# A change to a kernel

A Trainium2 kernel in Tile. Each change is traced through the code before it is run; then its result is given, and at the end why.

## The inputs

From the reference program:

~~~python
D_MODEL = 1024
BATCH = 1
SEQ = 512
DEPTH = 1
CHUNK = 64
EPS = 1e-6
A_HEADS = 8
A_HEAD_DIM = 64
A_WIDTH = A_HEADS * A_HEAD_DIM
A_LEFT_CHUNKS = 8
A_MAX_REL = 128
B_HEADS = 8
B_KEY_DIM = 64
B_VAL_DIM = 64
B_KWIDTH = B_HEADS * B_KEY_DIM
B_VWIDTH = B_HEADS * B_VAL_DIM
C_HEADS = 8
C_Q_RANK = 256
C_KV_RANK = 128
C_NOPE = 64
C_ROPE = 32
C_V = 64
C_WIDTH = C_HEADS * C_V
C_QBLOCK = 128
ROPE_BASE = 10000.0
N_BRANCH = 3
BRANCH_WIDTH = 512
D_FF = 4 * D_MODEL
IN_SPLIT_SIZES = (A_WIDTH, A_WIDTH, A_WIDTH,
                  B_KWIDTH, B_KWIDTH, B_VWIDTH, B_VWIDTH,
                  C_Q_RANK, C_KV_RANK, C_ROPE,
                  N_BRANCH * D_MODEL)
IN_COLS = sum(IN_SPLIT_SIZES)
DEPTH_2 = 2
Q_BLOCK = 128
N_MIXERS = 2
SB_HEADS = 16
SB_HEAD_DIM = D_MODEL // SB_HEADS
DIFF_HEADS = 8
DIFF_HEAD_DIM = D_MODEL // (2 * DIFF_HEADS)
DIFF_V_DIM = 2 * DIFF_HEAD_DIM
ROPE_THETA = 500000.0
ROT_DIM = DIFF_HEAD_DIM // 4
D_FF_2 = -(-8 * D_MODEL // (3 * 256)) * 256
def setup_inputs(seed=0):
    out = dict(first_inputs(seed))
    for name, value in second_inputs(seed + 1).items():
        if name != "x":
            out[name + "_2"] = value
    return out
def setup_inputs(seed=0):
    import zlib
    import numpy as np
    out = dict(_drawn_inputs(seed))
    spreads = {}
    factors = {'rel_bias': 3.809,
     'mla_q_norm_g': 8.0,
     'mla_kv_norm_g': 7.627,
     'attn_norm_2': 3.023,
     'q_norm_2': 8.0,
     'k_norm_2': 8.0,
     'lambda_q1_2': 4.648,
     'lambda_k1_2': 3.596,
     'lambda_q2_2': 3.644,
     'lambda_k2_2': 8.0,
     'sub_norm_2': 28.834,
     'ffn_norm_2': 3.21}
    for name, (base, spread) in spreads.items():
        noise = np.random.default_rng([zlib.crc32(name.encode()), seed]).standard_normal(out[name].shape)
        drawn = base * np.exp(spread * noise) if base else spread * noise
        out[name] = __import__('jax').numpy.asarray(drawn.astype(out[name].dtype))
    for name, factor in factors.items():
        out[name] = (out[name] * factor).astype(out[name].dtype)
    return out
~~~

## The kernel

This version passes the check below. Parts that the changes do not touch are left out, as marked.

~~~python
import math
from collections import deque
from contextlib import ExitStack
import concourse.bass as bass
import concourse.tile as tile
from concourse import mybir
from concourse.masks import make_identity
from concourse._compat import with_exitstack
F32 = mybir.dt.float32
F32R = mybir.dt.float32r
I32 = mybir.dt.int32
U8 = mybir.dt.uint8
AF = mybir.ActivationFunctionType
ALU = mybir.AluOpType
AX = mybir.AxisListType
PSUM = bass.MemoryType.PSUM
P = 128
T = 512
NT = T // P
D = 1024
# ... lines 21 to 26 stand in the diff
C_ALL, GATES = 3584, 4000
MLA_FREQ = [float(10000.0 ** (-(2 * i) / 32.0)) for i in range(16)]
DIF_FREQ = [float(500000.0 ** (-(2 * i) / 16.0)) for i in range(8)]
NF = 24
LAM_INIT = 0.8 - 0.6 * math.exp(-0.3)
V_MIX, V_FFN, V_FIN, V_AT2, V_FF2, V_MQ, V_MKV, V_LB, V_HG, V_SUB = 0, 8, 16, 24, 40, 56, 58, 59, 63, 64
NV = 65
def _parts(value, bits, n):
    out, rest = [], value
    for _ in range(n - 1):
        m, e = math.frexp(rest)
        p = math.ldexp(round(m * (1 << bits)), e - bits)
        out.append(p)
        rest -= p
    out.append(rest)
    return out
class Mla:
    def __init__(self):
        self.cts, self.cT, self.qT, self.krT, self.ss = [], [], {}, None, None
class Weave:
# ... lines 47 to 51 left out
    def add(self, name, gen, after=()):
        self.fillers.append((name, gen, set(after)))
# ... lines 54 to 70 left out
        todo, live = deque(chains), []
# ... lines 72 to 95 left out
def pe_f32(cols):
    return cols * 4 / 2400.0
# ... lines 98 to 119 left out
):
    nc = tc.nc
    const = ctx.enter_context(tc.tile_pool(name="const", reuse_waits="tile", bufs=1))
    wp = ctx.enter_context(tc.tile_pool(name="wp", reuse_waits="tile", bufs=3))
    xp = ctx.enter_context(tc.tile_pool(name="xp", reuse_waits="tile", bufs=1))
    hp = ctx.enter_context(tc.tile_pool(name="hp", reuse_waits="tile", bufs=NK))
    nrm = ctx.enter_context(tc.tile_pool(name="nrm", reuse_waits="tile", bufs=1))
    ps_g = ctx.enter_context(tc.tile_pool(name="ps_g", reuse_waits="tile", bufs=4, space=PSUM))
    ps_s = ctx.enter_context(tc.tile_pool(name="ps_s", reuse_waits="tile", bufs=2, space=PSUM))
    ps_t = ctx.enter_context(tc.tile_pool(name="ps_t", reuse_waits="tile", bufs=2, space=PSUM))
    def f32(ap):
        return ap.bitcast(F32)
    def psum_g():
        return ps_g.tile([P, 512], F32, tag="g", name="g")
    def psum_s():
        return ps_s.tile([P, 512], F32, tag="s", name="s")
    def psum_t():
        return ps_t.tile([P, 512], F32, tag="t", name="t")
    vec = const.tile([P, NV], F32, name="vec")
    nc.sync.dma_start(vec, vecs)
    ident = const.tile([P, P], F32, name="ident")
    make_identity(nc, ident)
    ones = const.tile([P, P], F32, name="ones")
# ... lines 143 to 150 left out
    def load_w(aps, kt, cols):
        n = kt * cols
        raw = wp.tile([P, 1024], F32, tag="wr", name="wr", bufs=2)
        h = wp.tile([P, 1024], F32R, tag="wh", name="wh")
# ... lines 155 to 161 left out
        eng = lo_engine.pop(0)
# ... lines 163 to 171 left out
        nc.tensor.matmul(ps, lh, rh, start=start, stop=False)
        nc.tensor.matmul(ps, lh, rl, start=False, stop=False)
        last_mm[0] = nc.tensor.matmul(ps, ll, rh, start=False, stop=stop).ins
    def ws_gemm(w, k0, nk, c0, xs, cols=P, m=P, sub=None):
        ps = psum_g()
# ... lines 177 to 186 left out
    def xs_gemm(w, c0, cols, xs, chunks=None, before=None):
        pss = [psum_g() for _ in range(NT)]
        k0 = 0
# ... lines 190 to 201 left out
    def ws_steps(w, k0, nk, c0, xs, use, bank=psum_g):
        ps = bank()
# ... lines 204 to 214 left out
    def out_parts(w, k0, k1, ys, after=None):
        n = k1 - k0
        nm = max(i for i in (1, 2, 4, 8) if i * n <= 8)
        def steps(m0):
            wh, wl = load_w([(wview(w, k0, n, m0 * P, nm * P), n)], n, nm * P)
            for m in range(m0, m0 + nm):
                c = slice((m - m0) * P, (m - m0 + 1) * P)
                ps = psum_g()
                for k in range(n):
                    yh, yl = ys[k0 + k]
                    mm3(ps, wh[:, k, c], wl[:, k, c], yh, yl, k == 0, k == n - 1)
                nc.vector.tensor_tensor(x[m], ps, x[m], op=ALU.add)
                if after is not None:
                    after(m)
                yield n * 0.65, 0.5
        return [steps(m0) for m0 in range(0, NK, nm)]
# ... lines 231 to 233 left out
        for k0 in range(0, NK, kc):
# ... lines 235 to 243 left out
    def split(pool, src, scale, tag, one_tag=False):
        h = pool.tile([P, T], F32R, tag=tag if one_tag else tag + "h", name=tag + "h")
        l = pool.tile([P, T], F32R, tag=tag if one_tag else tag + "l", name=tag + "l")
        if scale is None:
            nc.scalar.activation(h, src, AF.Copy)
            nc.vector.tensor_tensor(l, src, f32(h), op=ALU.subtract)
        else:
            nc.scalar.activation(h, src, AF.Copy, scale=scale)
            nc.vector.scalar_tensor_tensor(l, src, scale, f32(h), op0=ALU.mult, op1=ALU.subtract)
        return h, l
    x = [xp.tile([P, T], F32, tag=f"x{k}", name=f"x{k}") for k in range(NK)]
    class Norm:
        def __init__(self, pool, bufs=1):
            self.acc = None
            self.pool, self.bufs, self.n = pool, bufs, 0
        def add(self, src, scale=None):
            sq = self.pool.tile([P, T], F32, tag="sq", name="sq", bufs=2)
            if scale is None:
                nc.scalar.activation(sq, src, AF.Square)
            else:
                nc.scalar.activation(sq, src, AF.Square, scale=scale)
            if self.acc is None:
                self.acc = self.pool.tile([P, T], F32, tag="acc", name="acc", bufs=self.bufs)
                nc.gpsimd.tensor_copy(self.acc, sq)
            else:
                self.n += 1
                (nc.vector if self.n == NK - 1 else nc.gpsimd).tensor_tensor(self.acc, self.acc, sq, op=ALU.add)
        def mean(self):
            ps = psum_t()
            for t in range(NT):
                nc.tensor.matmul(ps[:, t:t + 1], self.acc[:, t * P:(t + 1) * P], ones[:, 0:1],
# ... lines 275 to 278 left out
    def rsqrt_small(v, n, scale=1.0):
        w = nrm.tile([P, 3, 32], F32, tag="r", name="r", bufs=4)
        a, y, u = w[:, 0, :n], w[:, 1, :n], w[:, 2, :n]
# ... lines 282 to 291 stand in the diff
        for t in range(NT):
            nc.vector.tensor_scalar(dg[:, t, :], ident, rt[:, t:t + 1], None, op0=ALU.mult)
        ps = psum_t()
        nc.tensor.matmul(ps, ones, dg.rearrange("p t q -> p (t q)"), start=True, stop=True)
        rb = (keep or nrm).tile([P, T], F32, tag="rb", name="rb", bufs=1)
        nc.scalar.activation(rb, ps, AF.Copy)
        return rb
    def prepare(k, gcol, norm, sq_scale=None, extra=None):
        hl = split(hp, x[k], vec[:, gcol + k:gcol + k + 1], "x")
        norm.add(x[k], sq_scale)
        return hl
    def residual(w, k0, nk, ys, after):
        for m in range(NK):
# ... lines 305 to 310 stand in the diff
        return tiles
    def softmax(sp, src, n, e=None):
        nm = sp.tile([P, 1], F32, tag="nm", name="nm", bufs=8)
        nc.vector.tensor_reduce(nm, src, AX.X, ALU.max, negate=True)
# ... lines 315 to 317 left out
        nc.scalar.activation(e[:, :n], src, AF.Exp, bias=nm, accum_out=sm)
# ... lines 319 to 321 left out
    def transpose_probs(sp, es, on_dve=(0, 1, 0), bufs=2):
        pts = [None] * NT
        for i, kbs in enumerate(((0,), (1, 3), (2,))):
            ps = psum_t()
            n = 0
            for kb in kbs:
                for t in range(kb, NT):
                    nc.tensor.transpose(ps[:, n:n + P], es[t][:, kb * P:(kb + 1) * P], ident)
                    n += P
            pt = sp.tile([P, n], F32, tag=f"pt{i}", name=f"pt{i}", bufs=bufs)
            if not on_dve[i]:
                nc.scalar.activation(pt, ps[:, :n], AF.Copy)
            else:
                nc.vector.tensor_copy(pt, ps[:, :n])
            o = 0
            for kb in kbs:
                pts[kb] = pt[:, o:o + (NT - kb) * P]
                o += (NT - kb) * P
        return pts
    last_pv = []
    def pv_pair(ptab, vtab):
        po = psum_t()
        for kb in range(NT):
# ... lines 345 to 391 left out
    def first_norm(vb_store, vbp):
        nonlocal rt
        with tc.tile_pool(name="n0", reuse_waits="tile", bufs=1) as n0:
            norm = Norm(n0)
# ... lines 396 to 418 left out
    def mixer1():
        nonlocal rb
        with ExitStack() as st:
            def pool(name, bufs):
                return st.enter_context(tc.tile_pool(name=name, reuse_waits="tile", bufs=bufs))
            yp = pool("y1", 8)
            pp = pool("p1", 6)
# ... lines 426 to 431 left out
            hc = hgrn_consts(vbp)
# ... lines 433 to 435 left out
            def feature(name="f", bufs=7):
                return pp.tile([P, T], F32, tag=name, name=name, bufs=bufs)
            def tile_steps(c0, put, bank=psum_g):
                def use(ps):
                    nonlocal rb
                    if rb is None:
                        with tc.issue_after(last_mm[0]):
                            rb = broadcast(pp, rt, None, "h", 6)
# ... lines 444 to 463 left out
                g = pp.tile([P, T], F32, tag="sg", name="sg", bufs=2)
# ... lines 465 to 480 left out
            free = [0.0, 0.0]
# ... lines 482 to 516 left out
            weave = Weave()
# ... lines 518 to 538 left out
            weave.drain()
# ... lines 540 to 559 left out
    def attend(sp, free, score, vtab, values, yp, ys, p, vec, prev=None):
        es = [[None] * NT for _ in range(2)]
        pts, tok = [], None
# ... lines 563 to 581 left out
        ys[p] = split(yp, pv_pair(pts, vtab), None, "y")
        yield "do", 2.3, 0.7, 0.6
    def hgrn_masks(pool):
        masks = {}
        with tc.tile_pool(name="hct", reuse_waits="tile", bufs=1) as tp:
# ... lines 587 to 625 left out
    def hgrn_pair(pp, sp, yp, p, zqg, vb, masks, hc, hpads, free, ys):
        z, q, g = zqg
        lb, bs = hc
        def tmp(name, tag="h", bufs=6):
            return pp.tile([P, T], F32, tag=tag, name=name, bufs=bufs)
# ... lines 631 to 665 left out
        before = []
# ... lines 667 to 671 left out
        def span(s):
# ... lines 673 to 681 left out
            else:
# ... lines 683 to 687 left out
                ov = off[:, i, :].rearrange("p (b u c) -> p b u c", u=2, c=n)
                for b in range(T // s if n > 1 else 1):
                    at = b if n > 1 else slice(None)
# ... lines 691 to 704 left out
            def runs(a):
# ... lines 706 to 710 left out
            qz = hpads[0]
# ... lines 712 to 716 left out
        tok = yield "do", 0.0, 8.0, 4.0
# ... lines 718 to 721 left out
        ps = psum_t()
# ... lines 723 to 730 left out
        tok = yield "do", 0.1, 1.3, 1.2
        for i, s in enumerate(spans):
# ... lines 733 to 740 left out
            e, qz = cur
# ... lines 742 to 746 left out
            nc.vector.copy_predicated(dgf.rearrange("p n (b u s) -> p n b u s", u=2, s=s // 2)[:, :, :, 1, :],
                                      masks[s].unsqueeze(1).to_broadcast(shape),
                                      ps.rearrange("p (n b s) -> p n b s", n=2 * NT, s=s // 2))
            free.append((yield "do", 0.9, 0.7, 0.3))
            cur, tok = nxt, after
        e512, q512 = level(512)
        tok = yield "do", 0.0, 1.3, 1.2
        yield "at", tok
        offs = []
        for dst, parts in ((z, ((e512[:, 0:128], q512),)), (q, ((e512[:, 128:256], q512),)),
                           (cum, ((e256[:, 0:128], q256[:, 0:256]), (e256[:, 256:384], q256[:, 256:512])))):
            ps = psum_t()
            for i, (lh, rh) in enumerate(parts):
                nc.tensor.matmul(ps[:, i * 256:i * 256 + T // len(parts)], lh, rh, start=True, stop=True)
            nc.scalar.activation(dst, ps, AF.Copy)
            offs.append(dst.rearrange("p (c j q) -> p c j q", j=2, q=64))
        tok = yield "do", 2.6, 0.4, 0.6
        yield "at", tok
        po = psum_t()
        past = ((offs[2][:, 0:2], 2, 1), (offs[0], 4, 2)), ((offs[1], 4, 2),), ((offs[2][:, 2:4], 2, 3),), ()
        def pv(j, kb, c0, c1, rhs, start, stop):
            h = 2 * p + j
            o = po[64 * j:64 * j + 64, c0:c1]
            if len(rhs.shape) == 3:
                o = o.rearrange("p (c q) -> p c q", q=64)
            nc.tensor.matmul(o, vb[:, kb, h * 64:h * 64 + 64], rhs, start=start, stop=stop)
        for kb in range(NT):
            for j in range(2):
                pv(j, kb, kb * P, (kb + 1) * P, dg[:, kb, j, :], kb == 0, kb == 3)
            for src, n, t in past[kb]:
                for j in range(2):
                    pv(j, kb, t * P, t * P + n * 64, src[:, :, j, :], False, False)
        o = tmp("h_o", "he", 5)
# ... lines 780 to 787 stand in the diff
    bd64 = const.tile([P, P], F32, name="bd64")
    nc.gpsimd.memset(bd64, 0.0)
    nc.gpsimd.memset(bd64[0:64, 0:64], 1.0)
    nc.gpsimd.memset(bd64[64:128, 64:128], 1.0)
    sel2 = bd64[:, 0:128:64]
    def head_norm(sp, tag, o, sel, inv_n, bufs=None):
        sq = sp.tile([P, T], F32, tag=tag, name="hn_sq", bufs=bufs)
        nc.scalar.activation(sq, o, AF.Square)
        ps = psum_s()
        nc.tensor.matmul(ps, sel, sq, start=True, stop=True)
        v = sp.tile([P, T], F32, tag=tag, name="hn_v", bufs=bufs)
        nc.vector.tensor_scalar(v, ps, inv_n, EPS, op0=ALU.mult, op1=ALU.add)
# ... lines 800 to 810 stand in the diff
            jk = sp.tile([P, 256], F32, tag="e", name="c_jk")
            for t, ps in enumerate(pss):
                ct = sp.tile([P, 416], F32, tag="e", name="ct")
                nc.scalar.activation(ct, ps[:, :416], AF.Copy, scale=rt[:, t:t + 1])
                nc.scalar.activation(jk, ct[:, 0:256], AF.Square, accum_out=mla.ss[:, 0, t:t + 1])
                nc.scalar.activation(jk[:, :128], ct[:, 256:384], AF.Square, accum_out=mla.ss[:, 1, t:t + 1])
                mla.cts.append(ct)
        yield from xs_steps(w_in, C_ALL, 416, xs, use)
    def mla_prepare(mla, pp, sp, va):
        yield "need", "cin"
        cts, ss = mla.cts, mla.ss
        nc.vector.tensor_scalar(ss[:, 0, :], ss[:, 0, :], 1.0 / 256, None, op0=ALU.mult)
        nc.vector.tensor_scalar(ss[:, 1, :], ss[:, 1, :], 1.0 / 128, None, op0=ALU.mult)
        rc = rsqrt_small(ss.rearrange("p a t -> p (a t)"), 2 * NT)
# ... lines 825 to 828 left out
        rope(sp, lambda t: cts[t][:, 384:416].unsqueeze(1), 1, 16, 0, "rk")
        tok = yield "do", 0.0, 4.0, 3.0
        yield "at", tok
        for b in range(3):
            ps = psum_t()
            for t in range(NT):
                nc.tensor.transpose(ps[:, t * P:(t + 1) * P], cts[t][:, b * P:(b + 1) * P], ident)
            mla.cT.append(split(pp, ps, vec[:, V_MQ + b:V_MQ + b + 1], "h", one_tag=True))
            yield "do", 0.44, 0.7, 1.0
        mla.krT = pp.tile([P, T], F32, tag="f", name="krT", bufs=7)
        ps = psum_t()
        for t in range(NT):
            nc.tensor.transpose(ps[0:96, t * P:(t + 1) * P], cts[t][:, 320:416], ident)
        nc.vector.tensor_copy(mla.krT[64:96, :], ps[64:96, :])
        tok = yield "do", 0.44, 0.4, 0.5
        yield "at", tok
    def mla_pair(mla, p, pp, sp, yp, vb, va, free, ys):
# ... lines 846 to 873 left out
        ps = psum_g()
# ... lines 875 to 880 left out
        for j in range(2):
# ... lines 882 to 884 left out
            kT = va[:, 2 * (p % 2) + j, :][0:96]
# ... lines 886 to 890 left out
        ep, tag, bufs = ((pp, "he", 5), (sp, "e", 6))[p % 2]
# ... lines 892 to 897 left out
        yield from attend(sp, free, score, [lambda kb, j=j: v[:, kb, j * 64:j * 64 + 64] for j in range(2)],
                          None, yp, ys, p, 1.2, f"C{p - 1}" if p else None)
    def masked_scores(q, k, t):
        n = (t + 1) * P
        ps = psum_s()
# ... lines 903 to 905 left out
    ys = mixer1()
    with tc.tile_pool(name="n1", reuse_waits="tile", bufs=1) as n1:
        norm = Norm(n1)
# ... lines 909 to 911 left out
        rb = broadcast(n1, rt)
    nxt = []
    with tc.tile_pool(name="f1", reuse_waits="tile", bufs=2) as fp, tc.tile_pool(name="h1", reuse_waits="tile", bufs=16) as hid:
        norm = Norm(fp, 2)
        norm2 = Norm(fp, 2)
        for half in range(2):
            hs = []
            for f in range(16):
                ps = ws_gemm(w_ff1, 0, NK, (half * 16 + f) * P, xs)
                a = fp.tile([P, T], F32, tag="fa", name="fa")
                nc.vector.scalar_tensor_tensor(a, ps, 0.0, rb, op0=ALU.max, op1=ALU.mult)
                i = nc.scalar.activation(a, a, AF.Square)
                hs.append(split(hid, a, None, "hid"))
                if half == 1 and f == 15:
                    exp_log_table(i)
            def after(m):
                if half == 1:
                    fg = vec[:, V_FIN + m:V_FIN + m + 1]
                    norm.add(x[m])
                    nc.vector.tensor_scalar(x[m], x[m], fg, None, op0=ALU.mult)
                    nxt.append(prepare(m, V_AT2, norm2))
            residual(w_ff2, half * 16, 16, hs, after)
        xs = nxt
        r1 = rsqrt_small(norm.mean(), NT)
# ... lines 936 to 938 left out
        r2 = rsqrt_small(m2, NT)
        rt = nrm.tile([P, NT], F32, tag="rt", name="rt", bufs=1)
        nc.vector.tensor_tensor(rt, r1, r2, op=ALU.mult)
        rb = broadcast(fp, rt)
    def mixer_sb():
# ... lines 944 to 964 stand in the diff
            def values(c):
                def use(pss):
                    for t, ps in enumerate(pss):
                        nc.scalar.activation(vs[c][:, t, :], ps, AF.Copy, scale=rt[:, t:t + 1])
# ... lines 969 to 991 stand in the diff
                nc.vector.tensor_tensor(zd, zd, mneg.unsqueeze(1).to_broadcast([P, len(ends), P]), op=ALU.add)
                t0 = sp.tile([P, T], F32, tag="st", name="st", bufs=3)
                nc.scalar.activation(t0, z, AF.Abs)
                nc.scalar.activation(t0, t0, AF.Exp, scale=-1.0)
                nc.scalar.activation(t0, t0, AF.Ln, bias=ones[:, 0:1])
                nc.vector.scalar_tensor_tensor(t0, z, 0.0, t0, op0=ALU.max, op1=ALU.add)
                c = sp.tile([P, T], F32, tag="e", name="sc")
                nc.vector.tensor_tensor_scan(c[:, ::-1], runs[end][:, ::-1], t0[:, ::-1], 0.0,
                                             op0=ALU.mult, op1=ALU.add)
                nc.vector.tensor_tensor(c, z, c, op=ALU.subtract)
                nc.scalar.activation(c, c, AF.Exp)
                for j, t, o in segs:
                    es[j][t] = c[:, o:o + (t + 1) * P]
            def chain(p):
                yield "need", f"qk{p}"
                es = [[None] * NT for _ in range(2)]
                pts, done = [], []
                banks = [([(0, 0, 0), (0, 2, P)], P), ([(0, 1, 0), (1, 1, 2 * P)], 2 * P), ([(0, 3, 0)], T),
                         ([(1, 0, 0), (1, 2, P)], P), ([(1, 3, 0)], T)]
                order = [0, 1, 2, 3, "t0", 4, "t1"]
                for o in order:
# ... lines 1013 to 1025 stand in the diff
                v = vs[p // 4]
                po = pv_pair(pts, [lambda kb, h=2 * (p % 4) + j: v[:, kb, h * 64:h * 64 + 64] for j in range(2)])
                ys[p] = split(yp, po, None, "y")
                yield "do", 2.3, 0.8, 0.5
# ... lines 1030 to 1036 stand in the diff
            weave.run([(f"c{p}", chain(p)) for p in range(8)])
            weave.drain()
            norm = Norm(sp)
            nx = []
            lo_engine[:] = [nc.vector]
            for part in out_parts(w_out2[0], *OUT_PARTS[-1], ys, lambda m: nx.append(prepare(m, V_FF2, norm))):
                for _ in part:
                    pass
            rt_ = rsqrt_small(norm.mean(), NT)
            return rt_, broadcast(sp, rt_), nx
    def swiglu(layer, after_of):
        with tc.tile_pool(name=f"f2{layer}", reuse_waits="tile", bufs=2) as fp, tc.tile_pool(name=f"h2{layer}", reuse_waits="tile", bufs=22) as hid:
            hs = []
            for f in range(22):
                pg = ws_gemm(w_gate2[layer], 0, NK, f * P, xs)
                g = fp.tile([P, T], F32, tag="sg", name="sg")
                nc.vector.tensor_tensor(g, pg, rb, op=ALU.mult)
# ... lines 1054 to 1056 left out
                nc.gpsimd.tensor_tensor(g, g, rb, op=ALU.mult)
# ... lines 1058 to 1060 left out
                hs.append(split(hid, a, None, "hid"))
            norm = Norm(fp)
            residual(w_down2[layer], 0, 22, hs, after_of(norm))
            return rsqrt_small(norm.mean(), NT) if norm.acc is not None else None
    rt, rb, xs = mixer_sb()
    nxt = []
    rt = swiglu(0, lambda norm: lambda m: nxt.append(prepare(m, V_AT2 + 8, norm)))
    xs = nxt
    def mixer_diff():
        with ExitStack() as st:
# ... lines 1071 to 1077 stand in the diff
            lam = big.tile([P, 4], F32, tag="lam", name="lam")
            for i in range(2):
                nc.vector.tensor_tensor(lw, rw[:, 2 + 2 * i, :], rw[:, 3 + 2 * i, :], op=ALU.mult)
                nc.vector.tensor_reduce(lam[:, i:i + 1], lw, AX.X, ALU.add)
            nc.scalar.activation(lam[:, 0:2], lam[:, 0:2], AF.Exp)
            nc.vector.scalar_tensor_tensor(lam[:, 2:3], lam[:, 1:2], -1.0, lam[:, 0:1], op0=ALU.mult, op1=ALU.add)
            nc.vector.tensor_scalar(lam[:, 3:4], lam[:, 2:3], LAM_INIT, -1.0, op0=ALU.add, op1=ALU.mult)
# ... lines 1085 to 1104 stand in the diff
                    nc.vector.tensor_tensor(av, av, r.unsqueeze(2).to_broadcast([P, 16, 64]), op=ALU.mult)
                    rope_at(sp, a.rearrange("p t (h d) -> p t h d", d=64)[:, :, :, 0:16], [P, NT, 4, 8],
                            cs[:, 0, :, 16:24].unsqueeze(2), cs[:, 1, :, 16:24].unsqueeze(2), "rd")
                    store[g] = a
                    weave.vec = max(weave.vec, weave.clock) + 5.0
                    ready[g] = weave.vec + 4.0
                return xs_steps(w_in2[1], c0, 256, xs, use)
            def values(g):
                def use(pss):
                    vs[g] = pp.tile([P, NT, 256], F32, tag="v3", name="v3")
                    for t, ps in enumerate(pss):
                        nc.scalar.activation(vs[g][:, t, :], ps[:, :256], AF.Copy, scale=rt[:, t:t + 1])
                return xs_steps(w_in2[1], 2 * D + g * 256, 256, xs, use)
            free = [0.0, 0.0]
            def chain(h):
                g, hh = divmod(h, 2)
# ... lines 1121 to 1146 stand in the diff
                    nc.vector.tensor_reduce(nm[:, :m], zv, AX.X, ALU.max, negate=True)
                    if t not in sums:
                        sums[t] = sp.tile([P, 2], F32, tag="sm", name="sm", bufs=8)
                    e = sp.tile([P, T], F32, tag="e", name="e")
                    for i, a in enumerate(maps):
                        nc.scalar.activation(e[:, i * n:(i + 1) * n], zv[:, i, :], AF.Exp, bias=nm[:, i:i + 1],
                                             accum_out=sums[t][:, a:a + 1])
                        es[a, t] = e[:, i * n:(i + 1) * n]
                    if (1, t) in es:
                        r = sp.tile([P, 2], F32, tag="rs", name="rs", bufs=8)
                        nc.vector.reciprocal(r, sums[t])
                        e1, e2 = es[0, t], es[1, t]
                        nc.gpsimd.tensor_scalar(e2, e2, r[:, 1:2], nlam, op0=ALU.mult, op1=ALU.mult)
                        nc.vector.scalar_tensor_tensor(e1, e1, r[:, 0:1], e2, op0=ALU.mult, op1=ALU.add)
                for maps, t in (((0,), 3), ((1,), 3), ((0,), 2), ((1,), 2), ((0, 1), 1), ((0, 1), 0)):
# ... lines 1162 to 1168 stand in the diff
                yield "at", tok + 1.0
                pts = transpose_probs(sp, [es[0, t] for t in range(NT)], (0, 1, 0))
                tok = yield "do", 1.1, 0.9, 0.6
# ... lines 1172 to 1203 stand in the diff
            return rt_, broadcast(sp, rt_), nx
    rt, rb, xs = mixer_diff()
    swiglu(1, lambda norm: lambda m: nc.sync.dma_start(out[m * P:(m + 1) * P, :], x[m]))
def kernel(**inputs):
# ... lines 1208 to 1236 left out
    for name, a in feed.items():
        a = np.ascontiguousarray(a)
        arrays[f"in_{name}"] = a
        args.append(nc.dram_tensor(f"in_{name}", a.shape, mybir.dt.from_np(a.dtype), kind="ExternalInput").ap())
    args.append(nc.dram_tensor("out_0", (D, T), F32, kind="ExternalOutput").ap())
# ... lines 1242 to 1245 left out
~~~

## The check

Each version is built for the chip and then run in the instruction-level simulator with its race detector on. The run must end, and the outputs must be finite and agree with the reference within bounds. A version can fail by a data race, a semaphore race, a deadlock, NaN or inf, wrong values, a read of memory that it has not written, or a refusal by the build. The simulator fills memory that was never written with NaN and refuses most reads of bytes that still belong to an earlier tile. Tile gives a tile its slot at its first write; tiles of one tag take their slots in the order in which the code first writes them, while other ready work may be reordered; a deadlock over slots is found when the kernel is built. The race detector takes semaphore waits and drains, with what follows from them, as order. Queue order serves between TensorE's matmuls and transposes, except in the row-tile case below; on another engine it does not order a compute instruction's write after an earlier compute instruction's read, whatever the distance. It also counts as data races, when nothing orders them, two engines on one PSUM bank and 32-partition quadrant, reads included; two matmuls from different row tiles of one tiling mode into one bank and quadrant; and two Pool instructions in which different Q7 cores both read or both write the same 16 partitions, the cores being counted from each operand's start partition. A wait on an engine's compute instruction covers its earlier compute instructions. Most reads of SBUF or PSUM bytes last written under another tensor's name are refused, padding included.

## Change 1, to the kernel above

~~~diff
--- before.py
+++ after.py
@@ -21,6 +21,7 @@
 NK = D // P
 EPS = 1e-6
 OUT_PARTS = ((0, 6), (6, 8))
+DIF_PARTS = ((0, 4), (4, 6), (6, 8))
 NEG = -1.0e30
 A_Q, A_K, A_V = 0, 512, 1024
 B_Q, B_F, B_I, B_G = 1536, 2048, 2560, 3072
@@ -282,10 +283,9 @@
         nc.vector.tensor_scalar(a, v, scale, EPS, op0=ALU.mult, op1=ALU.add)
         nc.scalar.activation(y, a, AF.Ln)
         nc.scalar.activation(y, y, AF.Exp, scale=-0.5)
-        nc.vector.tensor_tensor(u, y, y, op=ALU.mult)
-        nc.vector.tensor_tensor(u, u, a, op=ALU.mult)
-        nc.vector.tensor_scalar(u, u, -0.5, 1.5, op0=ALU.mult, op1=ALU.add)
-        nc.vector.tensor_tensor(y, y, u, op=ALU.mult)
+        nc.vector.scalar_tensor_tensor(u, a, -0.5, y, op0=ALU.mult, op1=ALU.mult)
+        nc.vector.tensor_tensor(u, u, y, op=ALU.mult)
+        nc.vector.scalar_tensor_tensor(y, u, 1.5, y, op0=ALU.add, op1=ALU.mult)
         return y
     def broadcast(pool, rt, keep=None, tag="sq", bufs=2):
         dg = pool.tile([P, NT, P], F32, tag=tag, name="dg", bufs=bufs)
@@ -305,6 +305,25 @@
             ps = ws_gemm(w, k0, nk, m * P, ys)
             nc.vector.tensor_tensor(x[m], ps, x[m], op=ALU.add)
             after(m)
+    def own_half(j):
+        return slice(64 * j, 64 * j + 64), slice(64 - 64 * j, 128 - 64 * j)
+    def stack_queries(q, src, eng):
+        for j in range(2):
+            own, other = own_half(j)
+            nc.scalar.activation(q[j][own, :], src[own, :], AF.Copy)
+            eng.tensor_tensor(q[j][other, :], src[own, :], f32(q[j][own, :]), op=ALU.subtract)
+    def stack_keys(k, src, eng):
+        for j in range(2):
+            own, other = own_half(j)
+            nc.scalar.activation(k[j][own, 0, :], src[own, :], AF.Copy)
+            eng.tensor_tensor(k[j][own, 1, :], src[own, :], f32(k[j][own, 0, :]), op=ALU.subtract)
+            nc.vector.tensor_copy(k[j][other], k[j][own])
+    def stacked_scores(z, o, q, k, t):
+        n = max(256, (t + 1) * P)
+        for i in range(2):
+            nc.tensor.matmul(z[:, o:o + n], q[:, t * P:(t + 1) * P], k[:, i, :n], start=i == 0, stop=i == 1)
+    def pe_stacked(t):
+        return max(256, (t + 1) * P) * 2 / 2400.0
     def head_pads(tiles):
         for j, t in enumerate(tiles):
             nc.gpsimd.memset(t[64 - 64 * j:128 - 64 * j], 0.0)
@@ -780,8 +799,7 @@
         nc.scalar.activation(o, po, AF.Copy)
         tok = yield "do", 3.0, 0.1, 1.2
         yield "at", tok
-        inv = head_norm(pp, "he", o, bd64, 1.0 / 64, 5)
-        nc.vector.tensor_tensor(o, o, inv, op=ALU.mult)
+        head_norm(pp, "he", o, bd64, 1.0 / 64, 5)
         nc.vector.scalar_tensor_tensor(o, o, vec[:, V_HG:V_HG + 1], g, op0=ALU.mult, op1=ALU.mult)
         ys[p] = split(yp, o, None, "y")
         yield "do", 0.9, 3.5, 2.0
@@ -800,11 +818,10 @@
         y = sp.tile([P, T], F32, tag=tag, name="hn_y", bufs=bufs)
         nc.scalar.activation(y, v, AF.Ln)
         nc.scalar.activation(y, y, AF.Exp, scale=-0.5)
+        nc.gpsimd.tensor_tensor(o, o, y, op=ALU.mult)
+        nc.vector.scalar_tensor_tensor(v, v, -0.5, y, op0=ALU.mult, op1=ALU.mult)
         nc.vector.tensor_tensor(v, v, y, op=ALU.mult)
-        nc.vector.tensor_tensor(v, v, y, op=ALU.mult)
-        nc.vector.tensor_scalar(v, v, -0.5, 1.5, op0=ALU.mult, op1=ALU.add)
-        nc.vector.tensor_tensor(y, y, v, op=ALU.mult)
-        return y
+        nc.vector.scalar_tensor_tensor(o, v, 1.5, o, op0=ALU.add, op1=ALU.mult)
     def mla_inputs(mla, sp, pp):
         mla.ss = sp.tile([P, 2, NT], F32, tag="c_ss", name="c_ss", bufs=1)
         def use(pss):
@@ -944,21 +961,17 @@
         lo_engine[:] = [nc.gpsimd]
         with ExitStack() as st:
             big = st.enter_context(tc.tile_pool(name="b2", reuse_waits="tile", bufs=1))
-            pp = st.enter_context(tc.tile_pool(name="p2", reuse_waits="tile", bufs=3))
+            pp = st.enter_context(tc.tile_pool(name="p2", reuse_waits="tile", bufs=2))
             yp = st.enter_context(tc.tile_pool(name="y2", reuse_waits="tile", bufs=8))
             sp = st.enter_context(tc.tile_pool(name="s2", reuse_waits="tile", bufs=10))
             mneg = big.tile([P, P], F32, tag="mneg", name="mneg")
             nc.gpsimd.memset(mneg, 0.0)
             nc.gpsimd.affine_select(mneg, mneg, [[-1, P]], ALU.is_gt, NEG, base=0, channel_multiplier=1)
-            runs = {}
-            for end in (T, P, 2 * P):
-                one = big.tile([P, T], F32, tag=f"one{end}", name=f"one{end}")
-                nc.gpsimd.memset(one, 1.0)
-                if end < T:
-                    nc.gpsimd.memset(one[:, end - 1:end], 0.0)
-                runs[end] = one
-            pads = [head_pads([big.tile([P, T], F32, tag=f"qz{i}{j}", name=f"qz{i}{j}") for j in range(2)])
-                    for i in range(3)]
+            one = big.tile([P, 768], F32, tag="one", name="one")
+            nc.gpsimd.memset(one, 1.0)
+            nc.gpsimd.memset(one[:, 255:256], 0.0)
+            runs = {T: one[:, 256:768], P: one[:, 128:640], 2 * P: one[:, 0:512]}
+            qs = [[big.tile([P, T], F32R, tag=f"qz{i}{j}", name=f"qz{i}{j}") for j in range(2)] for i in range(2)]
             vs = [big.tile([P, NT, 512], F32, tag=f"v2{c}", name=f"v2{c}") for c in range(2)]
             rb1 = broadcast(sp, r1, big)
             ks, ys = {}, {}
@@ -969,23 +982,22 @@
                 return xs_steps(w_in2[0], 2 * D + c * 512, 512, xs, use)
             def queries_keys(p):
                 def use_q(ps):
-                    for j in range(2):
-                        r = slice(64 * j, 64 * j + 64)
-                        nc.vector.scalar_tensor_tensor(pads[p % 3][j][r, :], ps[r, :], 0.125, rb[r, :],
-                                                       op0=ALU.mult, op1=ALU.mult)
+                    w = sp.tile([P, T], F32, tag="st", name="w", bufs=3)
+                    nc.vector.scalar_tensor_tensor(w, ps, 0.125, rb, op0=ALU.mult, op1=ALU.mult)
+                    stack_queries(qs[p % 2], w, nc.vector)
                 def use_k(ps):
-                    ks[p] = pp.tile([P, T], F32, tag="k", name="k")
-                    nc.vector.tensor_tensor(ks[p], ps, rb, op=ALU.mult)
+                    ks[p] = [pp.tile([P, 2, T], F32R, tag=f"k{j}", name=f"k{j}") for j in range(2)]
+                    w = sp.tile([P, T], F32, tag="st", name="w", bufs=3)
+                    nc.vector.tensor_tensor(w, ps, rb, op=ALU.mult)
+                    stack_keys(ks[p], w, nc.vector)
                     nc.gpsimd.tensor_tensor(x[p], x[p], rb1, op=ALU.mult)
                 yield from ws_steps(w_in2[0], 0, NK, p * P, xs, use_q)
                 yield from ws_steps(w_in2[0], 0, NK, D + p * P, xs, use_k)
             free = [0.0, 0.0]
             def weights(p, segs, end, es):
-                qz, k = pads[p % 3], ks[p]
                 z = psum_s()
                 for j, t, o in segs:
-                    n = (t + 1) * P
-                    nc.tensor.matmul(z[:, o:o + n], qz[j][:, t * P:n], k[:, :n], start=True, stop=True)
+                    stacked_scores(z, o, qs[p % 2][j], ks[p][j], t)
                 ends = [(o + t * P) // P for j, t, o in segs]
                 step = ends[-1] - ends[0] if len(ends) > 1 else 1
                 zd = z.rearrange("p (b q) -> p b q", q=P)[:, ends[0]:ends[-1] + 1:step, :]
@@ -1013,13 +1025,15 @@
                     if isinstance(o, int):
                         yield "at", free.pop(0)
                         weights(p, *banks[o], es)
-                        tok = yield "do", pe_f32(T), 2.6, 3.0
+                        tok = yield "do", sum(pe_stacked(t) for j, t, c in banks[o][0]), 2.6, 3.0
                         free.append(tok)
                         done.append(tok)
                     else:
                         j = int(o[1])
+                        if p:
+                            yield "need", f"c{p - 1}"
                         yield "at", done[2 + 2 * j]
-                        pts.append(transpose_probs(sp, es[j], (1, 1, 1), 3))
+                        pts.append(transpose_probs(sp, es[j], (1, 1, 1)))
                         tok = yield "do", 1.1, 1.4, 0.5
                 yield "need", f"v{p // 4}"
                 yield "at", tok
@@ -1030,7 +1044,7 @@
             weave = Weave()
             for f in ("qk0", "qk1", "v0", "qk2", "qk3", "qk4", "v1", "qk5", "qk6", "qk7"):
                 i = int(f[-1])
-                weave.add(f, values(i) if f[0] == "v" else queries_keys(i), [f"c{i - 3}"] if f[0] == "q" and i > 2 else [])
+                weave.add(f, values(i) if f[0] == "v" else queries_keys(i), [f"c{i - 2}"] if f[0] == "q" and i > 1 else [])
             for k0, k1 in OUT_PARTS[:-1]:
                 for i, part in enumerate(out_parts(w_out2[0], k0, k1, ys)):
                     weave.add(f"o{k0}{i}", part, [f"c{k}" for k in range(k1)])
@@ -1071,7 +1085,7 @@
             big = st.enter_context(tc.tile_pool(name="b3", reuse_waits="tile", bufs=1))
             pp = st.enter_context(tc.tile_pool(name="p3", reuse_waits="tile", bufs=2))
             yp = st.enter_context(tc.tile_pool(name="y3", reuse_waits="tile", bufs=8))
-            sp = st.enter_context(tc.tile_pool(name="s3", reuse_waits="tile", bufs=12))
+            sp = st.enter_context(tc.tile_pool(name="s3", reuse_waits="tile", bufs=10))
             rw = big.tile([P, 6, 64], F32, tag="rw", name="rw")
             nc.sync.dma_start(rw, rows.unsqueeze(0).to_broadcast([P, 6, 64]))
             lw = big.tile([P, 64], F32, tag="lw", name="lw")
@@ -1085,20 +1099,22 @@
             nlam = lam[:, 3:4]
             sg = big.tile([P, 1], F32, tag="subg", name="subg")
             nc.vector.tensor_scalar(sg, vec[:, V_SUB:V_SUB + 1], 1.0 - LAM_INIT, None, op0=ALU.mult)
-            pads = [head_pads([big.tile([P, T], F32, tag=f"qz{i}{j}", name=f"qz{i}{j}") for j in range(2)])
-                    for i in range(2)]
+            stacks = [[big.tile([P, T], F32R, tag=f"qz{i}{j}", name=f"qz{i}{j}") for j in range(2)] for i in range(2)]
             qs, ks, vs, ys, ready = {}, {}, {}, {}, {}
             def queries_keys(store, g, c0, grow, scale, tag):
                 def use(pss):
                     a = pp.tile([P, NT, 256], F32, tag=tag, name=tag)
                     ss = sp.tile([P, NT, 4], F32, tag=tag + "ss", name=tag + "ss", bufs=2)
-                    sq = sp.tile([P, NT, 256], F32, tag="qsq", name="qsq", bufs=1)
                     for t, ps in enumerate(pss):
                         nc.scalar.activation(a[:, t, :], ps[:, :256], AF.Copy, scale=rt[:, t:t + 1])
-                    nc.scalar.activation(sq, a, AF.Square)
+                    sq = {}
+                    for t in range(0, NT, 2):
+                        sq[t] = sp.tile([P, 2, 256], F32, tag="sq", name="qsq", bufs=2)
+                        nc.scalar.activation(sq[t], a[:, t:t + 2, :], AF.Square)
                     av = a.rearrange("p t (h d) -> p (t h) d", d=64)
                     nc.gpsimd.tensor_tensor(av, av, rw[:, grow, :].unsqueeze(1).to_broadcast([P, 16, 64]), op=ALU.mult)
-                    nc.vector.tensor_reduce(ss, sq.rearrange("p t (h d) -> p t h d", d=64), AX.X, ALU.add)
+                    for t in range(0, NT, 2):
+                        nc.vector.tensor_reduce(ss[:, t:t + 2], sq[t].rearrange("p t (h d) -> p t h d", d=64), AX.X, ALU.add)
                     r = rsqrt_small(ss.rearrange("p t h -> p (t h)"), 16, 1.0 / 64)
                     if scale != 1.0:
                         nc.vector.tensor_scalar(r, r, scale, None, op0=ALU.mult)
@@ -1121,26 +1137,25 @@
                 hc = slice(hh * P, (hh + 1) * P)
                 yield "need", f"k{g}"
                 yield "at", ready[g]
-                qz = pads[h % 2]
+                qz = stacks[h % 2]
                 ps = psum_t()
                 for t in range(NT):
                     nc.tensor.transpose(ps[:, t * P:(t + 1) * P], qs[g][:, t, hc], ident)
-                nc.scalar.activation(qz[0][0:64, :], ps[0:64, :], AF.Copy)
-                nc.scalar.activation(qz[1][64:128, :], ps[64:128, :], AF.Copy)
-                yield "do", 0.44, 1.0, 0.5
-                kT = sp.tile([P, T], F32, tag="kT", name="kT", bufs=2)
+                stack_queries(qz, ps, nc.vector)
+                yield "do", 0.44, 1.5, 0.5
+                kT = [sp.tile([P, 2, T], F32R, tag=f"kT{j}", name=f"kT{j}", bufs=2) for j in range(2)]
                 ps = psum_t()
                 for t in range(NT):
                     nc.tensor.transpose(ps[:, t * P:(t + 1) * P], ks[g][:, t, hc], ident)
-                nc.scalar.activation(kT, ps, AF.Copy)
-                tok = yield "do", 0.44, 0.5, 0.5
+                stack_keys(kT, ps, nc.vector)
+                tok = yield "do", 0.44, 2.5, 0.5
                 yield "at", tok
                 es, sums = {}, {}
                 def softened(maps, t):
                     n, m = (t + 1) * P, len(maps)
                     z = psum_s()
                     for i, a in enumerate(maps):
-                        nc.tensor.matmul(z[:, i * n:(i + 1) * n], qz[a][:, t * P:n], kT[:, :n], start=True, stop=True)
+                        stacked_scores(z, i * n, qz[a], kT[a], t)
                     zv = z[:, :m * n].rearrange("p (m n) -> p m n", m=m)
                     nc.vector.memset(zv[0:64, :, n - 64:n], NEG)
                     nm = sp.tile([P, 2], F32, tag="nm", name="nm", bufs=8)
@@ -1162,7 +1177,7 @@
                     yield "at", free.pop(0)
                     softened(maps, t)
                     n = len(maps) * (t + 1) * P
-                    tok = yield "do", pe_f32(n), 0.4 + n / 512 * 1.1, 1.2
+                    tok = yield "do", len(maps) * pe_stacked(t), 0.4 + n / 512 * 1.1, 1.2
                     free.append(tok)
                 if h:
                     yield "need", f"d{h - 1}"
@@ -1172,32 +1187,40 @@
                 yield "need", f"v{g}"
                 yield "at", tok
                 po = psum_t()
-                for kb in range(NT):
-                    nc.tensor.matmul(po[:, kb * P:], vs[g][:, kb, hc], pts[kb], start=(kb == 0), stop=(kb == NT - 1))
+                for t in range(NT):
+                    for kb in range(t + 1):
+                        nc.tensor.matmul(po[:, t * P:(t + 1) * P], pts[kb][:, (t - kb) * P:(t - kb + 1) * P],
+                                         vs[g][:, kb, hc], start=kb == 0, stop=kb == t)
                 o = sp.tile([P, T], F32, tag="e", name="d_o")
                 nc.scalar.activation(o, po, AF.Copy)
-                tok = yield "do", 2.2, 0.3, 1.2
+                sq = sp.tile([P, T], F32, tag="e", name="d_sq")
+                nc.scalar.activation(sq, o, AF.Square)
+                ov = o.rearrange("p (t d) -> p t d", d=P)
+                ss = sp.tile([P, NT], F32, tag="ss", name="ss", bufs=2)
+                nc.vector.tensor_reduce(ss, sq.rearrange("p (t d) -> p t d", d=P), AX.X, ALU.add)
+                r = rsqrt_small(ss, NT, 1.0 / P)
+                nc.vector.tensor_tensor(ov, ov, r.unsqueeze(2).to_broadcast([P, NT, P]), op=ALU.mult)
+                tok = yield "do", 2.2, 1.5, 4.0
                 yield "at", tok
-                yield "at", free.pop(0)
-                inv = head_norm(sp, "e", o, ones, 1.0 / 128)
-                nc.vector.tensor_tensor(o, o, inv, op=ALU.mult)
-                ys[h] = split(yp, o, sg, "y")
-                tok = yield "do", 0.9, 3.5, 1.0
-                free.append(tok)
+                ps = psum_t()
+                for t in range(NT):
+                    nc.tensor.transpose(ps[:, t * P:(t + 1) * P], ov[:, t, :], ident)
+                ys[h] = split(yp, ps, sg, "y")
+                yield "do", 0.44, 0.7, 1.0
             weave = Weave()
             for g in range(4):
                 after = [f"d{2 * g - 3}"] if g > 1 else []
                 weave.add(f"q{g}", queries_keys(qs, g, g * 256, 0, 0.125, "qa"), after)
                 weave.add(f"k{g}", queries_keys(ks, g, D + g * 256, 1, 1.0, "ka"))
                 weave.add(f"v{g}", values(g))
-            for k0, k1 in OUT_PARTS[:-1]:
+            for k0, k1 in DIF_PARTS[:-1]:
                 for i, part in enumerate(out_parts(w_out2[1], k0, k1, ys)):
                     weave.add(f"o{k0}{i}", part, [f"d{k}" for k in range(k1)])
             weave.run([(f"d{h}", chain(h)) for h in range(8)])
             weave.drain()
             norm = Norm(sp)
             nx = []
-            for part in out_parts(w_out2[1], *OUT_PARTS[-1], ys, lambda m: nx.append(prepare(m, V_FF2 + 8, norm))):
+            for part in out_parts(w_out2[1], *DIF_PARTS[-1], ys, lambda m: nx.append(prepare(m, V_FF2 + 8, norm))):
                 for _ in part:
                     pass
             rt_ = rsqrt_small(norm.mean(), NT)
~~~

### Trace

1. The hunks in order.
- `DIF_PARTS` is a new constant.
- `rsqrt_small` has its Newton step in three Vector operations.
- `own_half`, `stack_queries`, `stack_keys`, `stacked_scores` and `pe_stacked` are new helpers.
- `hgrn_pair` drops its multiply by `inv`, and `head_norm` now rescales `o` in place.
- `mixer_sb`: pool `p2` goes to 2 buffers, one 768-column `one` replaces three tiles, queries become F32R pairs `qs[p % 2]`, keys become tags `k0`/`k1` of `[P, 2, T]`, and `pt` goes from 3 buffers to 2. There is a new need on `c{p-1}`, and fillers wait for `c{i-2}`.
- `mixer_diff`: `s3` goes from 12 to 10, `stacks` replaces `pads`, `qsq` is cut into two `sq` tiles, and `kT` becomes two double tiles. The value product is transposed, with the norm along the free axis, and `DIF_PARTS` is used.

2. Newton algebra. `u = (a * -0.5) * y`, then `u *= y`, then `y = (u + 1.5) * y` gives y(1.5 - 0.5·a·y²), as before. In `head_norm`, Pool makes `o*y`, Vector makes v = -0.5·v·y², and the last line gives o·y·(1.5 - 0.5·v·y²). All Pool operands are in SBUF. Pool and Vector meet on `o`, where Tile places the semaphores. The printed callers are `hgrn_pair`, which stops using a return value, and `mixer_diff`, which no longer calls it. Tag `he` still holds `o`, sq, v and y, four of 5.

3. Stacked operands. For j=0, own is 0:64 and other is 64:128. `q[0][0:64]` is the high part and `q[0][64:128]` the low part. `k[0][own,0]` is high, `k[0][own,1]` is low, and the copy duplicates both into the other half. Pass i=0 sums qh·kh + ql·kh, and i=1 sums qh·kl + ql·kl, the full product of one head. For j=1 the halves swap. All 128 partitions are written before the matmul, so the removed zero padding is not missed.

4. Is the subtraction legal? `eng.tensor_tensor(q[j][other, :], src[own, :], f32(q[j][own, :]))` has both inputs starting at the same partition, and only the output moves by 64. With `src` in PSUM (`mixer_diff`), one input is PSUM and one SBUF, within the one-PSUM-input limit that the Trainium skill's PSUM page gives. `eng` is always `nc.vector`, so Pool never touches PSUM.

5. Widened scores overlap in the bank. Bank `[(0,0,0),(0,2,P)]`: t=0 writes 0:256, then t=2 writes 128:512. The second group's start clears the bank's bits, but the t=0 group has ended, and 128:256 is overwritten, then accumulated. The result is 0:128 for t=0 and 128:512 for t=2. Bank `[(0,1,0),(1,1,2P)]` writes 0:256 and 256:512. In `softened`, maps (0,1) at t=0 write 0:256 then 128:384, and the reads stop at 256. At t=1 the two are disjoint, and t=3 fills 512. None leaves the bank.

6. `runs`. The zero is at column 255. `one[:, 128:640]` sees it at 127 = P-1, `one[:, 0:512]` at 255 = 2P-1, and `one[:, 256:768]` never. These equal the old patterns.

7. Reuse of `qs` and `ks` in `mixer_sb`. `qk2` rewrites `qs[0]` and takes the third `k0`/`k1` tiles, and it waits for `c0`; `qk7` waits for `c5`. Each matches a depth of 2. `c0` needs `qk0` and `v0`, both ahead of `qk2` in the list; `c4` needs `qk4` (after `c2`) and `v1`. No circle appears.

8. `pt` with 2 buffers. A chain makes two sets. The next chain's `t0` now follows `yield "need", f"c{p - 1}"`, hence the previous `pv_pair`. Tag `e` takes five per chain. Chain p+1 starts after `qk{p+1}`, hence after `c{p-1}`, so at most ten are live out of ten.
Tag `st`: each `w` is read immediately by its own stack helper.

9. Tag `e` in `mixer_diff`, now 10. A chain writes six, four of them released only by its transposes. Can `d0` and `d1` fill ten before `d0` has its sixth? Strict alternation would put that tile eleventh. But `free = [0.0, 0.0]` lets `d0` take two turns if it leads, giving order d0,d0,d1,d0,d1,…: its sixth is then tenth and fits. `d1`'s fifth would wait on `d0`'s readers, which need none of `d1`'s tiles and can be scheduled ahead. `Weave`'s body is left out, so the actual interleaving cannot be fixed. Later chains are staggered by `need d{h-1}`. `d_o` and `d_sq` come after six releases. This stays a risk, not a shown fault.

10. `free` balance: the old tail's pop and append are both gone, so two tokens remain in circulation.

11. Value product. `pts[kb]` holds queries of blocks kb..3, and the slice `(t - kb) * P` picks block t. lhsT [keys, queries] and rhs [keys, 128] give [queries, d]. Groups run one t after another, so each start clears only finished groups. `ss` sums over d, `rsqrt_small(ss, NT, 1.0 / P)` matches the old 1/128, and after the transposes partition is d, where `sg` applies. `split` reads PSUM on Scalar then Vector, and Tile orders the two on the bank.

12. `sq` tiles: both halves are written, then reduced into `ss[:, 0:2]` and `ss[:, 2:4]`, shapes [P,2,4] from [P,2,4,64]. The Pool multiply of `a` follows the squares' reads by Tile's tracking. The `r` tiles in `nrm` are short-lived beside `rt`.

13. Space. `mixer_sb`: keys +10240, queries -4096, `one` -3072, `pt` -5120: 2048 bytes less than the passing version. `mixer_diff`: `kT` +12288, `e` -4096, `qsq` -4096, small `ss`: about +4128. Printed locals of `mixer_diff` afterwards: b3 10048, p3 24576, y3 32768, s3 54336 = 121728, plus rope scratch that is not printed. The passing `mixer_sb` had 37376 + 6144 + 32768 + 48128 = 124416 beside the same outer pools. That leaves 2688 bytes proven for the rope scratch, whose `bufs` is left out. The total cannot be closed.

14. `DIF_PARTS`: (0,4) gives n=4, nm=2, 4·256 = 1024 columns in `load_w`; (4,6) and (6,8) give n=2, nm=4, also 1024. Blocks 0..7 are covered once, with needs on `d0..d3` and `d0..d5`. Filler names `o0*` and `o4*` differ.

15. Weighing. Arithmetic, masks, operand rules and first writes all close. The riskiest new access is the overlapping score write, closed by `start=i == 0, stop=i == 1` running each group to its end before the next. What remains is the ten `e` slots (deadlock) and the rope scratch space (refusal), both resting on unseen lines. The forecast is a pass, with deadlock as the main alternative.

Verdict before the run: it passes the check (chance of passing: 74 in 100).

### Result

The version passed the check.

## Why change 1 passed

A near version deadlocked:

~~~text
DeadlockException: Deadlock detected!
Tile pt0_8237 (needed by I-8238, InstTensorCopy from kernel.py::354) is waiting for a slot of tag 'pt0' (without tag= or offset=, a tile's tag is its name) of pool 's2' (bufs=2); all of that tag's slots are held by pt0_8026, pt0_8115.
Tile t_8246 (needed by I-8247, InstMatmult from kernel.py::348) is waiting for a slot of tag 't' (without tag= or offset=, a tile's tag is its name) of pool 'ps_t' (bufs=2); all of that tag's slots are held by t_8232, t_8239.
[cut]
~~~

From that version to this one (the hunks that bear on the fault; 18 others are left out):

~~~diff
--- before.py
+++ after.py
@@ -1033,4 +1031,6 @@
                     else:
                         j = int(o[1])
+                        if p:
+                            yield "need", f"c{p - 1}"
                         yield "at", done[2 + 2 * j]
                         pts.append(transpose_probs(sp, es[j], (1, 1, 1)))
~~~

The change cuts the `pt` tags of pool `s2` from 3 slots to 2, and one chain writes two sets (`"t0"`, `"t1"`). Both sets stay held until that chain's `pv_pair` reads them. The easiest break is therefore a later chain's `"t0"` placed in the code before that `pv_pair`. The line that prevents it is `yield "need", f"c{p - 1}"`, taken under `if p:` before `transpose_probs`.

The near version has the 2 slots but not that line. Its message fits: `pt0_8237` waits with both slots held by `pt0_8026` and `pt0_8115`. Its bank is likely `t_8232`, the next group's `t_8239`, and the third group's transposes wait for `t_8246`. Transposing thus holds both `ps_t` banks, while the `pv_pair` that would free a `pt0` slot likely comes later and needs a bank itself.

The rule comes from the message and the stated slot order: tiles of one tag get slots in the order of first writes, so a reader placed behind a blocked write cannot free its slot if it needs a PSUM bank while the blocked write's group holds them all. The parent had 3 slots and no such wait.

The near version also differs in 18 hunks that are not printed. The printed part of the message names only slots of `pt0` and of the PSUM tag `t`, and that version with only the wait added is not run.

On a chip. No chip run of this version is shown, and a pass in the simulator leaves that open.

The trace in hindsight. Step 8 decides it: two sets per chain, two slots, and `need c{p-1}` ahead of the next `"t0"`. Its count of ten `e` tiles also holds, five `weights` calls in each of two chains. Step 13 recounts to -2048, about +4128, 121728, 124416 and 2688 bytes. Step 15 calls the overlapping score write the riskiest access, though the near run points to step 8. Step 9 rested on the left-out body of `Weave`, and step 13 on unprinted rope scratch. The pass settles both for this build: ten `e` slots caused no deadlock and the space was enough.

To carry over. When a change cuts the slots of a tag that interleaved chains write, count the tiles that one chain holds at once and, if the slots hold no more, find the wait that puts its last reader before the next chain's first write. Check also whether that reader needs a PSUM bank which the blocked writer's group holds.
